# A change to a kernel

A Trainium2 kernel in Tile for eight cores. Each change is traced through the code before it is run; then its result is given, and at the end why.

## The inputs

From the reference program:

~~~python
D_MODEL = 1024
BATCH = 1
SEQ = 1024
DEPTH = 2
CHUNK = 64
HEAD_DIM = 64
A_Q_HEADS = 8
A_KV_HEADS = 2
A_WINDOW = 128
A_WINDOW_CHUNKS = A_WINDOW // CHUNK
B_HEADS = 8
SB_BLOCK = 128
C_HEADS = 16
C_LEFT_CHUNKS = 8
C_REL_CLIP = 256
C_REL_SIZE = (CHUNK - 1) + C_REL_CLIP + 1
T5_BUCKETS = 32
T5_MAX_DIST = 128
N_GROUPS = 4
EXPERTS_PER_GROUP = 8
N_EXPERTS = N_GROUPS * EXPERTS_PER_GROUP
D_EXPERT = 512
MOE_TOP_K = 2
MOE_BLOCK = 128
DEEPNORM_ALPHA = (2 * DEPTH) ** 0.25
DEEPNORM_BETA = (8 * DEPTH) ** -0.25
LN_EPS = 1e-5
NEG_INF = -1e30
N_EVEN = (DEPTH + 1) // 2
N_ODD = DEPTH // 2
A_Q_W = A_Q_HEADS * HEAD_DIM
A_KV_W = A_KV_HEADS * HEAD_DIM
B_W = B_HEADS * HEAD_DIM
AB_SPLIT_SIZES = (A_Q_W, A_KV_W, A_KV_W, B_W, B_W, B_W)
AB_IN = sum(AB_SPLIT_SIZES)
AB_OUT = A_Q_W + B_W
C_W = C_HEADS * HEAD_DIM
kernel_name = "hybrid_swa_stickbreak_chunkattn_hmoe"
_drawn_inputs = setup_float32
def setup_float32(seed: int = 0) -> dict:
    key = jax.random.key(0)
    ks = jax.random.split(key, 18)
    f32 = jnp.float32
    nrm = lambda k, shape, sc: jax.random.normal(k, shape, f32) * sc
    return {
        "x": nrm(ks[0], (BATCH, SEQ, D_MODEL), 1.0),
        "ab_w_in": nrm(ks[1], (N_EVEN, D_MODEL, AB_IN), D_MODEL ** -0.5),
        "ab_w_out": nrm(ks[2], (N_EVEN, AB_OUT, D_MODEL), AB_OUT ** -0.5 * DEEPNORM_BETA),
        "ab_sinks": nrm(ks[3], (N_EVEN, A_Q_HEADS), 0.5),
        "t5_bias": nrm(ks[4], (T5_BUCKETS, A_Q_HEADS), 0.5),
        "c_w_in": nrm(ks[5], (N_ODD, D_MODEL, 3 * C_W), D_MODEL ** -0.5),
        "c_w_out": nrm(ks[6], (N_ODD, C_W, D_MODEL), C_W ** -0.5 * DEEPNORM_BETA),
        "c_rel_bias": nrm(ks[7], (N_ODD, C_HEADS, C_REL_SIZE), 0.5),
        "ln_gain": 1.0 + nrm(ks[8], (DEPTH, 2, D_MODEL), 0.02),
        "ln_bias": nrm(ks[9], (DEPTH, 2, D_MODEL), 0.02),
        "moe_w_group": nrm(ks[10], (DEPTH, D_MODEL, N_GROUPS), D_MODEL ** -0.5),
        "moe_b_group": nrm(ks[11], (DEPTH, N_GROUPS), 0.01),
        "moe_w_router": nrm(ks[12], (DEPTH, N_GROUPS, D_MODEL, EXPERTS_PER_GROUP), D_MODEL ** -0.5),
        "moe_b_router": nrm(ks[13], (DEPTH, N_GROUPS, EXPERTS_PER_GROUP), 0.01),
        "moe_w_gate": nrm(ks[14], (DEPTH, N_EXPERTS, D_MODEL, D_EXPERT), D_MODEL ** -0.5),
        "moe_w_up": nrm(ks[15], (DEPTH, N_EXPERTS, D_MODEL, D_EXPERT), D_MODEL ** -0.5),
        "moe_w_down": nrm(ks[16], (DEPTH, N_EXPERTS, D_EXPERT, D_MODEL), D_EXPERT ** -0.5 * DEEPNORM_BETA),
    }
def setup_float32(seed=0):
    import zlib
    import numpy as np
    out = dict(_drawn_inputs(seed))
    spreads = {}
    factors = {'ab_sinks': 25.416,
     'c_rel_bias': 2.957,
     'moe_b_group': 17.033,
     'moe_b_router': 7.258,
     't5_bias': 2.956}
    for name, (base, spread) in spreads.items():
        noise = np.random.default_rng([zlib.crc32(name.encode()), seed]).standard_normal(out[name].shape)
        drawn = base * np.exp(spread * noise) if base else spread * noise
        out[name] = jnp.asarray(drawn.astype(out[name].dtype))
    for name, factor in factors.items():
        out[name] = (out[name] * factor).astype(out[name].dtype)
    return out
def setup_inputs():
    return {k: jnp.asarray(v).astype(jnp.bfloat16) for k, v in setup_float32(0).items()}
~~~

## The kernel

This version passes the check below. Parts that the changes do not touch are left out, as marked.

~~~python
import numpy as np
import ml_dtypes
import concourse.bass as bass
import concourse.tile as tile
from concourse import mybir
from concourse.kernels.custom_comms.mesh import (
    tile_mesh_allgather_device,
    tile_mesh_alltoall_device,
    tile_mesh_einops_device,
)
ACT = mybir.ActivationFunctionType
ALU = mybir.AluOpType
AX = mybir.AxisListType
BF = mybir.dt.bfloat16
F32 = mybir.dt.float32
F16 = mybir.dt.float16
U32 = mybir.dt.uint32
RG = [list(range(8))]
NEG = -1e30
ALPHA = float((2 * 2) ** 0.25)
EPS = 1e-5
IA = 1.0 / ALPHA
C = 24
NE = 4
M = NE * C
def input_shard_spec():
    return {}
def _t5_bucket(rel):
    nb, max_exact = 16, 8
    ret = np.where(rel > 0, nb, 0)
    n = np.abs(rel)
    nf = np.maximum(n, 1).astype(np.float32)
    large = max_exact + (
        np.log(nf / np.float32(max_exact)) / np.float32(np.log(128 / max_exact)) * np.float32(nb - max_exact)
    ).astype(np.int32)
    large = np.minimum(large, nb - 1)
    return ret + np.where(n < max_exact, n, large)
def _constants():
    p = np.arange(128)
    ident = np.eye(128)
    tri = -(p[:, None] >= p[None, :]).astype(np.float32)
    nones = -np.ones((128, 128))
    upper = (p[:, None] < p[None, :]).astype(np.float32)
    anti = (p[:, None] + p[None, :] == 127).astype(np.float32)
    onehot = np.zeros((128, 384))
    r = np.arange(383)
    onehot[_t5_bucket(r - 255), r] = 1.0
    return np.concatenate([ident, tri, nones, upper, anti, onehot], axis=1).astype(ml_dtypes.bfloat16)
def kernel(tc, ins, outs):
# ... lines 50 to 53 left out
    def enter(guard):
        obj = guard.__enter__()
        ctx.append(guard)
        return obj
    const = enter(tc.sbuf_pool(name="const", bufs=1))
# ... lines 59 to 62 left out
    wide = [None]
    def open_wide(name):
        wide[0] = tc.psum_pool(name=name, bufs=1)
        return wide[0].__enter__()
    def close_wide():
        wide[0].__exit__(None, None, None)
    psum = [open_wide("wide0")]
    def pbank(shape, dtype=F32, name="pbank"):
        return psum1.tile(shape, dtype, name=name, tag="b1", bufs=2)
    def pbig(shape, dtype=F32, name="pbig"):
        return psum[0].tile(shape, dtype, name=name, tag="big", bufs=3)
    def after(inst, *others):
        for o in others:
            tc.add_manual_dep(
                inst.ins,
                o.ins.name,
                mybir.DependencyInfo(mybir.DependencyClass.Sync, mybir.DependencyReason.DATA),
                reason="bulk loads behind the small ones",
            )
    def act_set(name, pin=True):
        ins_ = nc.scalar.preload_act_table_set(name)
        if pin:
            tc.keep_in_program_order(ins_)
        return ins_
    def warm(n, scratch=None):
        if scratch is None:
            scratch = pbank([128, 512], name="warm")[:]
        for _ in range(n):
            nc.tensor.matmul(scratch, lhsT=zero[:], rhs=cst[:, 0:512], start=True, stop=True, skip_group_check=True)
    act_set("softplus")
    flip = [0]
    fence = []
    def evac(dst, src, scale=None):
        flip[0] ^= 1
        if flip[0]:
            if scale is None:
                nc.vector.tensor_copy(dst, src)
            else:
                nc.vector.tensor_scalar_mul(dst, src, scale)
        elif scale is None:
            nc.scalar.copy(dst, src)
        else:
            nc.scalar.mul(dst, src, scale)
    cst = const.tile([128, 1024], BF, name="cst")
    nc.sync.dma_start(out=cst[:], in_=nc.inline_tensor(_constants(), name="cst_table")[:, :])
    ident, tri, nones, upper, anti = (cst[:, i * 128 : (i + 1) * 128] for i in range(5))
    oh5 = cst[0:32, 640 : 640 + 383]
    zero = const.tile([128, 128], BF, name="zero")
    nc.vector.memset(zero[:], 0.0)
    dram = enter(tc.tile_pool(name="dram", bufs=1, space=bass.MemoryType.DRAM))
    ph0 = tc.sbuf_pool(name="ph0", bufs=1)
    p0 = ph0.__enter__()
    wo = p0.tile([128, 8, 1024], BF, name="wo")
    qkvt = [p0.tile([128, 1024], BF, name=n) for n in ("qT", "kT")] + [p0.tile([128, 8, 128], BF, name="v")]
    yT = p0.tile([128, 1024], BF, name="yT")
# ... lines 118 to 120 left out
    xT = p0.tile([128, 8, 1024], BF, name="xT")
    wqk = p0.tile([128, 8, 384], BF, name="wqk")
    ph0x = tc.sbuf_pool(name="ph0x", bufs=1)
    p0 = ph0x.__enter__()
    xin = p0.tile([128, 8, 1024], BF, name="xin")
    w_ab = ins["ab_w_in"][0].rearrange("(t p) n -> p t n", p=128)
    kvh = pid // 4
    def load_x(lo, hi):
        for t in range(lo, hi):
            nc.sync.dma_start(out=xin[:, t, :], in_=x_in[0, t * 128 : (t + 1) * 128, :])
    def load_wab(*cols):
        for dst, src in cols:
            nc.sync.dma_start(out=wqk[:, :, dst : dst + 64], in_=w_ab[:, :, bass.ds(src, 64)])
    load_x(0, 4)
    load_wab((0, pid * 64), (64, pid * 64 + 768), (128, kvh * 64 + 512), (192, pid * 64 + 1280))
    load_x(4, 8)
    load_wab((256, kvh * 64 + 640), (320, pid * 64 + 1792))
    xown = const.tile([128, 1024], BF, name="xown")
    nc.sync.dma_start(out=xown[:], in_=x_in[0, bass.ds(pid * 128, 128), :])
    sink = const.tile([128, 1], BF, name="sink")
    nc.gpsimd.dma_start(out=sink[:], in_=ins["ab_sinks"][0:1, bass.ds(pid, 1)].partition_broadcast(128))
    t5c = const.tile([32, 1], BF, name="t5c")
    nc.gpsimd.dma_start(out=t5c[:], in_=ins["t5_bias"][:, bass.ds(pid, 1)])
    rel = const.tile([128, 2, 3], BF, name="rel")
    for h in range(2):
        for kt in range(3):
            n = 128 if kt < 2 else 64
            nc.gpsimd.dma_start(
                out=rel[0:n, h, kt : kt + 1],
                in_=ins["c_rel_bias"][0, bass.ds(pid * 2 + h, 1), kt * 128 : kt * 128 + n].rearrange("o n -> n o"),
            )
    t5b = const.tile([32, 128], BF, name="t5b")
    nc.gpsimd.tensor_copy(t5b[:], t5c[:].to_broadcast([32, 128]))
    sinkf = const.tile([128, 1], F32, name="sinkf")
    nc.gpsimd.tensor_copy(sinkf[:], sink[:])
    wr = const.tile([128, 2, 8, 40], BF, name="wr")
    rb = const.tile([1, 2, 40], BF, name="rb")
    ones1 = const.tile([1, 128], BF, name="ones1")
    nc.vector.memset(ones1[:], 1.0)
    nc.vector.memset(wr[:, :, :, 4:8], 0.0)
    nc.vector.memset(rb[:, :, 4:8], NEG)
    for l in range(2):
        nc.sync.dma_start(out=wr[:, l, :, 0:4], in_=ins["moe_w_group"][l].rearrange("(t p) g -> p t g", p=128))
        for g in range(4):
            nc.sync.dma_start(
                out=wr[:, l, :, 8 + 8 * g : 16 + 8 * g],
                in_=ins["moe_w_router"][l, g].rearrange("(t p) e -> p t e", p=128),
            )
        nc.sync.dma_start(out=rb[:, l, 0:4], in_=ins["moe_b_group"][l : l + 1, :])
        nc.sync.dma_start(out=rb[:, l, 8:40], in_=ins["moe_b_router"][l : l + 1].rearrange("o g e -> o (g e)"))
    w1 = const.tile([128, 8, 384], BF, name="w1")
    w_c = ins["c_w_in"][0].rearrange("(t p) n -> p t n", p=128)
    nhalf = const.tile([128, 1], F32, name="nhalf")
    nc.vector.memset(nhalf[:], -0.5)
    iota = const.tile([128, 8 * M], F16, name="iota")
    nc.gpsimd.iota(iota[:], pattern=[[1, 8 * M]], base=0, channel_multiplier=0, allow_small_or_imprecise_dtypes=True)
    lnt = {}
    def load_ln(l, *behind):
        for nm in ("ln_gain", "ln_bias"):
            lnt[nm] = keep.tile([128, 2, 1024], BF, name=nm)
            dma = nc.sync.dma_start(
                out=lnt[nm][:].rearrange("p k n -> p (k n)"),
                in_=ins[nm][l : l + 1].rearrange("o k n -> o (k n)").partition_broadcast(128),
            )
            after(dma, *behind)
    load_ln(0)
    def expert_weights(nm, l, e):
        return ins[nm][l, bass.ds(e, 1)].rearrange("o (t p) f -> p (o t) f", p=128)
    def load_weights(l, experts, *behind, parts=3):
        tiles = []
        for e in experts:
            g = pools[e // 2].tile([128, 8, 512], BF, name="wg", tag="wg")
            u = pools[e // 2].tile([128, 8, 512], BF, name="wu", tag="wu")
            d = pools[e // 2].tile([128, 4, 1024], BF, name="wd", tag="wd")
            tiles.append((g, u, d))
            load_parts(l, e, tiles[-1], (0, 1, 2)[:parts], *behind)
        return tiles
    def load_parts(l, e, tiles, which, *behind):
        for k in which:
            nm = ("moe_w_gate", "moe_w_up", "moe_w_down")[k]
            dma = nc.sync.dma_start(out=tiles[k][:], in_=expert_weights(nm, l, e * 8 + pid))
            after(dma, *behind)
    def toeplitz(name, vec, width, n):
        buf = dram.tile([128, width], BF, name=name + "_d")
        nc.sync.dma_start(out=buf[:], in_=vec)
        res = const.tile([128, n], BF, name=name)
        b = buf[:]
        src = bass.AP(b.tensor, b.offset + 127, [[width - 1, 128], [1, n]])
        fence.append(nc.sync.dma_start(out=res[:], in_=src))
        return res
    qdone = [None]
    def project_qk(tiles, w, h, rhs_of, which=(0, 1)):
        for i, dst in [(k, tiles[k]) for k in which]:
            ps = pbank([128, 512])
            for d in range(8):
                nc.tensor.matmul(
                    ps[:], lhsT=w[:, d, i * 128 : (i + 1) * 128], rhs=rhs_of(d, h), start=d == 0, stop=d == 7
                )
            if i == 0:
                qdone[0] = nc.scalar.mul(dst[:, h * 512 : (h + 1) * 512], ps[:], 0.125)
            else:
                nc.vector.tensor_copy(dst[:, h * 512 : (h + 1) * 512], ps[:])
    def project_v(tiles, w, lhs_of):
        for t2 in range(2):
            ps = pbank([128, 4, 128])
            for t in range(4):
                for d in range(8):
                    nc.tensor.matmul(
                        ps[:, t, :], lhsT=lhs_of(d, t2 * 4 + t), rhs=w[:, d, 256:384], start=d == 0, stop=d == 7
                    )
            evac(tiles[2][:, t2 * 4 : t2 * 4 + 4, :], ps[:])
    def transpose_x(t2):
        pt = pbig([128, 2, 8, 128], BF, name="pt")
        for t in range(2):
            for d in range(8):
                nc.tensor.transpose(pt[:, t, d, :], xin[:, 2 * t2 + t, d * 128 : (d + 1) * 128], ident)
        for t in range(2):
            o = (2 * t2 + t) * 128
            evac(xT[:, :, o : o + 128], pt[:, t])
    def bias_a():
        pv = pbank([128, 383])
        nc.tensor.matmul(pv[:], lhsT=t5b[:], rhs=oh5, start=True, stop=True)
        vec5 = p0.tile([128, 383], BF, name="vec5")
        nc.vector.tensor_copy(vec5[:], pv[:])
        biasA = toeplitz("biasA", vec5[:], 383, 256)
        nc.gpsimd.memset(biasA[0:64, 0:64], NEG)
        nc.gpsimd.memset(biasA[0:64, 192:256], NEG)
        nc.gpsimd.memset(biasA[64:128, 0:128], NEG)
        negt = const.tile([128, 128], BF, name="negt")
        nc.vector.memset(negt[:], NEG)
        return biasA, negt
    biasC = []
    def bias_c():
        for h in range(2):
            vecc = keep.tile([128, 767], BF, name=f"vecc{h}")
            pv2 = pbank([128, 320])
            for kt in range(3):
                n = 128 if kt < 2 else 64
                relb = keep.tile([128, 128], BF, name=f"relb{h}{kt}")
                nc.gpsimd.tensor_copy(relb[0:n, :], rel[0:n, h, kt : kt + 1].to_broadcast([n, 128]))
                r0 = 702 - 128 * kt - (n - 1) - 383
                nc.tensor.matmul(
                    pv2[:, r0 : r0 + n], lhsT=relb[0:n, :], rhs=anti[0:n, 128 - n : 128], start=True, stop=True
                )
            nc.vector.tensor_copy(vecc[:, 383:703], pv2[:])
            nc.vector.tensor_copy(vecc[:, 0:383], vecc[:, 383:384].to_broadcast([128, 383]))
            nc.vector.memset(vecc[:, 703:767], 0.0)
            bc = toeplitz(f"biasC{h}", vecc[:], 767, 640)
            nc.gpsimd.memset(bc[0:64, 576:640], NEG)
            nc.gpsimd.memset(bc[64:128, 0:64], NEG)
            biasC.append(bc)
    x_cols = lambda d, h: xT[:, d, h * 512 : (h + 1) * 512]
    v = qkvt[2]
    vps = []
    def v_tile(t):
        if t % 4 == 0:
            vps.append(pbank([128, 4, 128], name="vps"))
        for d in range(8):
            nc.tensor.matmul(
                vps[-1][:, t % 4, :],
                lhsT=xT[:, d, t * 128 : (t + 1) * 128],
                rhs=wqk[:, d, 256:384],
                start=d == 0,
                stop=d == 7,
            )
        if t % 4 == 3:
            nc.vector.tensor_copy(v[:, t - 3 : t + 1, :], vps[-1][:])
    with tc.manual_schedule(engines={mybir.EngineType.PE, mybir.EngineType.DVE, mybir.EngineType.Activation}):
        transpose_x(0)
        transpose_x(1)
        project_qk(qkvt, wqk, 0, x_cols, (0,))
        transpose_x(2)
        project_qk(qkvt, wqk, 0, x_cols, (1,))
        transpose_x(3)
        for t in range(4):
            v_tile(t)
        biasA, negt = bias_a()
        project_qk(qkvt, wqk, 1, x_cols)
    qT, kT, v = qkvt
    for k in range(2):
        nc.sync.dma_start(
            out=wo[64 * k : 64 * k + 64, :, :],
            in_=ins["ab_w_out"][0, 512 * k : 512 * k + 512, :].rearrange("(r p) n -> p r n", p=64),
        )
    weights = load_weights(0, (0,), *fence) + load_weights(0, (1,), *fence, parts=2)
    ph0x.__exit__(None, None, None)
    ph0b = tc.sbuf_pool(name="ph0b", bufs=1)
    p0 = ph0b.__enter__()
    def scores_b(kb, between=()):
        W = 1024 - 128 * kb
        z = pbig([128, 1024], name="z")
        pieces = [(a, min(512, W - a)) for a in range(0, W, 512)]
        between = list(between)
        for a, n in pieces:
            if between:
                between.pop(0)()
            nc.tensor.matmul(
                z[:, a : a + n],
                lhsT=kT[64:128, kb * 128 : (kb + 1) * 128],
                rhs=qT[64:128, kb * 128 + a : kb * 128 + a + n],
                start=True,
                stop=False,
                skip_group_check=True,
            )
        for f in between:
            f()
        return W, z, pieces
    sp = [None] * 8
    tails = [None] * 8
    wB = [None] * 8
    def b_softplus(kb):
        W, z, pieces = scores_b(kb)
        s = p0.tile([128, W], BF, name=f"sp{kb}")
        nc.scalar.activation(s[:], z[:, 0:W], ACT.Softplus)
        nc.gpsimd.tensor_tensor(s[:, 0:128], s[:, 0:128], upper, op=ALU.mult)
        sp[kb] = s
        if kb < 7:
            tail = p0.tile([128, W - 128], BF, name=f"tail{kb}")
            if kb < 6:
                nc.vector.tensor_add(tail[:, 128:], sp[kb + 1][:, 128:], tails[kb + 1][:])
            nc.vector.tensor_copy(tail[:, 0:128], sp[kb + 1][:, 0:128])
            tails[kb] = tail
    def b_weights(kb, i2=None):
        if i2 is None:
            W, z, pieces = scores_b(kb)
        else:
            ps = pbank([128, 2, 256], name="psA")
            W, z, pieces = scores_b(kb, [lambda j=j: a_scores(ps, 2 * i2 + j, j) for j in range(2)])
            a_softmax(ps, i2)
        for a, n in pieces:
            nc.tensor.matmul(
                z[:, a : a + n], lhsT=tri, rhs=sp[kb][:, a : a + n], start=False, stop=kb == 7, skip_group_check=True
            )
        for a, n in pieces:
            lo = max(a, 128)
            if lo < a + n:
                nc.tensor.matmul(
                    z[:, lo : a + n],
                    lhsT=nones,
                    rhs=tails[kb][:, lo - 128 : a + n - 128],
                    start=False,
                    stop=True,
                    skip_group_check=True,
                )
        w = p0.tile([128, W], BF, name=f"wB{kb}")
        nc.scalar.activation(w[:], z[:, 0:W], ACT.Exp)
        nc.vector.tensor_tensor(w[:, 0:128], w[:, 0:128], upper, op=ALU.mult)
        wB[kb] = w
    pob = []
    def b_values_start():
        for h in range(2):
            pob.append(pbank([128, 512], name=f"pob{h}"))
    def b_values(kb):
        base = kb * 128
        for h in range(2):
            lo, hi = max(base, h * 512), (h + 1) * 512
            if lo < hi:
                nc.tensor.matmul(
                    pob[h][64:128, lo - h * 512 : 512],
                    lhsT=v[:, kb, 64:128],
                    rhs=wB[kb][:, lo - base : hi - base],
                    start=kb == 4 * h + 3,
                    stop=kb == 0,
                    skip_group_check=True,
                )
    mx = p0.tile([128, 8], F32, name="mx")
    nmx = p0.tile([128, 8], F32, name="nmx")
    sums = p0.tile([128, 8], F32, name="sums")
    esk = p0.tile([128, 8], F32, name="esk")
    pA = p0.tile([128, 8, 256], BF, name="pA")
    def a_scores(ps, i, j):
        lo = 0 if i else 128
        nc.tensor.matmul(
            ps[:, j, lo:256],
            lhsT=qT[0:64, i * 128 : (i + 1) * 128],
            rhs=kT[0:64, (i - 1) * 128 + lo : (i + 1) * 128],
            start=j == 0,
            stop=False,
            skip_group_check=True,
        )
    def a_softmax(ps, i2):
        for j in range(2):
            i = 2 * i2 + j
            if i == 0:
                nc.tensor.matmul(ps[:, j, 0:128], lhsT=ident, rhs=negt[:], start=False, stop=True, skip_group_check=True)
            lo = 0 if i else 128
            nc.tensor.matmul(
                ps[:, j, lo:256], lhsT=ident, rhs=biasA[:, lo:256], start=False, stop=True, skip_group_check=True
            )
        s2 = slice(2 * i2, 2 * i2 + 2)
        nc.vector.reduce_max(out=mx[:, s2], in_=ps[:], axis=AX.X)
        nc.vector.tensor_scalar(nmx[:, s2], mx[:, s2], sinkf[:], -1.0, op0=ALU.max, op1=ALU.mult)
        for j in range(2):
            i = 2 * i2 + j
            nc.scalar.activation(
                pA[:, i, :], ps[:, j, :], ACT.Exp, bias=nmx[:, i : i + 1], scale=1.0, accum_out=sums[:, i : i + 1]
            )
        nc.scalar.activation(esk[:, s2], nmx[:, s2], ACT.Exp, bias=sinkf[:], scale=1.0)
        nc.vector.tensor_add(sums[:, s2], sums[:, s2], esk[:, s2])
        nc.vector.reciprocal(sums[:, s2], sums[:, s2])
        for j in range(2):
            i = 2 * i2 + j
            nc.vector.tensor_scalar_mul(pA[:, i, :], pA[:, i, :], sums[:, i : i + 1])
    def a_transpose(i4):
        pt = pbank([128, 4, 2, 128], BF, name="ptA")
        for j in range(4):
            i = 4 * i4 + j
            for k in range(2):
                nc.tensor.transpose(pt[:, j, k, :], pA[:, i, k * 128 : (k + 1) * 128], ident)
        ptS = p0.tile([128, 4, 2, 128], BF, name="ptS", tag="ptS", bufs=2)
        nc.vector.tensor_copy(ptS[:], pt[:])
        return ptS
    def a_values(i4, ptS):
        po = pbank([128, 512], name="poA")
        for j in range(4):
            i = 4 * i4 + j
            dst = po[0:64, j * 128 : (j + 1) * 128]
            if i > 0:
                nc.tensor.matmul(dst, lhsT=v[:, i - 1, 0:64], rhs=ptS[:, j, 0, :], start=True, stop=False)
            nc.tensor.matmul(dst, lhsT=v[:, i, 0:64], rhs=ptS[:, j, 1, :], start=i == 0, stop=True)
        nc.vector.tensor_scalar_mul(yT[0:64, i4 * 512 : (i4 + 1) * 512], po[0:64, :], IA)
    with tc.manual_schedule(engines={mybir.EngineType.PE, mybir.EngineType.Activation}):
        for kb in (7, 6, 5, 4):
            b_softplus(kb)
        v_tile(4)
        b_softplus(3)
        v_tile(5)
        b_softplus(2)
        v_tile(6)
        b_softplus(1)
        v_tile(7)
        b_softplus(0)
        bias_c()
        act_set("exp_and_others", False)
        b_weights(7, 0)
        b_weights(6, 1)
        b_weights(5, 2)
        b_weights(4, 3)
        pt0 = a_transpose(0)
        b_weights(3)
        a_values(0, pt0)
        pt1 = a_transpose(1)
        b_weights(2)
        a_values(1, pt1)
        b_values_start()
        for kb in (7, 6, 5, 4, 3):
            b_values(kb)
        b_weights(1)
        b_values(2)
        b_weights(0)
        b_values(1)
        b_values(0)
        nc.vector.tensor_scalar_mul(yT[64:128, 0:512], pob[0][64:128, :], IA)
        nc.scalar.mul(yT[64:128, 512:1024], pob[1][64:128, :], IA)
    projected = [None]
    def a2a_and_project(y, wo_tile, resid):
        yR = keep.tile([128, 8, 128], BF, name="yR")
        tile_mesh_alltoall_device(
            tc, yR[:], y[:].rearrange("p (s f) -> p s f", s=8), replica_groups=RG
        )
        mix = []
        with tc.manual_schedule(engines={mybir.EngineType.PE}):
            warm(9, pbig([128, 1024], name="warm")[:, 0:512])
            for h in range(2):
                m = pbank([128, 512], name="mix")
                cols = slice(h * 512, (h + 1) * 512)
                nc.tensor.matmul(m[:], lhsT=ident, rhs=resid[:, cols], start=True, stop=False)
                for r in range(8):
                    mm = nc.tensor.matmul(m[:], lhsT=yR[:, r, :], rhs=wo_tile[:, r, cols], start=False, stop=r == 7)
                    projected[0] = mm
                mix.append(m)
            warm(8, pbig([128, 1024], name="warm")[:, 0:512])
        return mix
    def layer_norm(mix, li):
        gain, shift = lnt["ln_gain"][:, li % 2, :], lnt["ln_bias"][:, li % 2, :]
        stats = keep.tile([128, 2, 6], F32, name="ln_st")
        for h in range(2):
            nc.vector.bn_stats(stats[:, h, :], mix[h][:])
        mv = keep.tile([128, 2], F32, name="ln_mv")
        nc.vector.bn_aggr(mv[:], stats[:])
        rstd = keep.tile([128, 1], F32, name="ln_rs")
        nc.vector.tensor_scalar_add(rstd[:], mv[:, 1:2], EPS / (ALPHA * ALPHA))
        nc.gpsimd.tensor_tensor(rstd[:], rstd[:], nhalf[:], op=ALU.pow)
        tmp = keep.tile([128, 1024], F32, name="ln_t")
        yb = keep.tile([128, 1024], BF, name="ln_b", bufs=2)
        c0, c1 = slice(0, 512), slice(512, 1024)
        for c, m in ((c0, mix[0]), (c1, mix[1])):
            nc.vector.scalar_tensor_tensor(tmp[:, c], m[:], mv[:, 0:1], gain[:, c], op0=ALU.subtract, op1=ALU.mult)
        for c in (c0, c1):
            nc.vector.scalar_tensor_tensor(yb[:, c], tmp[:, c], rstd[:], shift[:, c], op0=ALU.mult, op1=ALU.add)
        return yb
    def transpose_tokens(pool, yb, name):
        yt = pool.tile([128, 8, 128], BF, name=name)
        for h in range(2):
            pt = pbank([128, 4, 128], BF, name="ptT")
            for d in range(4):
                o = (4 * h + d) * 128
                nc.tensor.transpose(pt[:, d, :], yb[:, o : o + 128], ident)
            if h == 0:
                nc.scalar.copy(yt[:, 0:4, :], pt[:])
            else:
                nc.vector.tensor_copy(yt[:, 4:8, :], pt[:])
        return yt
    slot0 = const.tile([128, 32], F32, name="slot0")
# ... lines 525 to 528 left out
    def overflow(pool, l, xb, xt, wt, idx, wts2, V2, cnt):
        I32 = mybir.dt.int32
        g, u, dn = wt
        cmax = pool.tile([1, 1], F32, name="cmax")
        nc.vector.reduce_max(out=cmax[:], in_=cnt[0:1].rearrange("p s e -> p (s e)"), axis=AX.X)
        cmi = pool.tile([1, 1], I32, name="cmi")
        nc.vector.tensor_copy(cmi[:], cmax[:])
        top = nc.values_load(cmi[0:1, 0:1], min_val=0, max_val=128, skip_runtime_bounds_check_because="a count of 128 tokens")
        with tc.If(top > C, preferred_fallthrough_block=False):
            over = pool.tile([128, 32], F32, name="over")
            nc.vector.tensor_sub(over[:], V2[:], slot0[:])
            nc.vector.tensor_scalar(over[:], over[:], float(C), None, op0=ALU.is_ge)
            wov = pool.tile([128, 34], F32, name="wov")
            junk2 = pool.tile([128, 32], F32, name="junk2")
# ... lines 543 to 551 left out
            extra = pool.tile([128, 1024], F32, name="extra")
            nc.vector.tensor_copy(extra[:], xb[:])
            hO = pool.tile([128, 4, 128], BF, name="hO")
            sgO = pool.tile([128, 128], BF, name="sgO")
            left = pool.tile([1, 34], I32, name="left")
            nc.vector.memset(left[:], 0)
            nc.vector.tensor_copy(left[0:1, 0:32].rearrange("p (e s) -> p s e", e=NE), cnt[0:1])
            with tc.For_i(0, 32, 1) as ex:
# ... lines 560 to 586 left out
                wsh = pool.tile([128, 33], F32, name="wsh")
                nc.vector.tensor_copy(wsh[:], wov[:, 1:34])
                nc.vector.tensor_copy(wov[:, 0:33], wsh[:])
                lsh = pool.tile([1, 33], I32, name="lsh")
# ... lines 591 to 593 left out
    def moe(pool, l, xb, wts):
        half = 4 * M
        xs = [pool.tile([128, 8, half], BF, name=f"xs{k}") for k in range(2)]
        xr = [pool.tile([128, 8, half], BF, name=f"xr{k}") for k in range(2)]
        cnt = pool.tile([16, 8, NE], BF, name="cnt")
        cnr = pool.tile([16, 8, NE], BF, name="cnr")
        P = pool.tile([128, 8 * M], BF, name="P")
        P2 = pool.tile([128, 8 * M], BF, name="P2")
        Ps = pool.tile([128, 8 * M], BF, name="Ps")
        g8 = pool.tile([128, 8], F32, name="g8")
        pen = pool.tile([128, 4], F32, name="pen")
        em = pool.tile([128, 4, 8], F32, name="em")
        t8 = pool.tile([128, 8], F32, name="t8")
        ti = pool.tile([128, 8], U32, name="ti")
        E = pool.tile([128, 32], BF, name="E")
        idx = pool.tile([128, 2], F32, name="idx")
        V = pool.tile([128, 32], F32, name="V")
        V2 = pool.tile([128, 32], F32, name="V2")
        slot = pool.tile([128, 2], F32, name="slot")
        junk = pool.tile([128, 2, 32], F32, name="junk")
        ngm = pool.tile([128, 2], F32, name="ngm")
        gs = pool.tile([128, 1], F32, name="gs")
        ge = pool.tile([128, 4], F32, name="ge")
        e1 = pool.tile([128, 1], F32, name="e1")
        wts2 = pool.tile([128, 2], F32, name="wts2")
        den = pool.tile([128, 1], F32, name="den")
        V_ = nc.vector
        with tc.manual_schedule(
            engines={mybir.EngineType.PE, mybir.EngineType.DVE, mybir.EngineType.Activation}
        ):
# ... lines 624 to 689 left out
            V_.reciprocal(den[:], den[:])
            V_.tensor_scalar_mul(wts2[:, 0:1], den[:], IA)
            V_.tensor_mul(wts2[:, 1:2], wts2[:, 0:1], e1[:])
            Pw = pool.tile([128, 8 * M], BF, name="Pw")
            V_.tensor_scalar(Pw[:], P[:], wts2[:, 0:1], None, op0=ALU.mult)
            V_.tensor_scalar(P2[:], P2[:], wts2[:, 1:2], None, op0=ALU.mult)
            Po = pool.tile([128, 8 * M], BF, name="Po")
            parts = []
# ... lines 698 to 702 left out
            most = pool.tile([1, NE], F32, name="most")
            nc.vector.reduce_max(out=most[:], in_=cnr[0:1].rearrange("p s e -> p e s"), axis=AX.X)
            rows_i = pool.tile([1, NE], mybir.dt.int32, name="rows_i")
            nc.vector.tensor_scalar(rows_i[:], most[:], float(C), 1.0, op0=ALU.min, op1=ALU.max)
            PT = pool.tile([128, 2, NE, 128], BF, name="PT")
# ... lines 708 to 713 left out
        rec = [pool.tile([128, NE, 1024], BF, name="rec0"), pool.tile([64, NE, 1024], BF, name="rec1")]
        hTs = {}
        acc3 = []
        def gate_up(e, m2):
            g, u, dn = wts[e]
            if m2 == 0:
                hTs[e] = pool.tile([128, 4, 8 * C], BF, name="hT", tag="hT", bufs=2)
# ... lines 721 to 734 left out
            if e == 0 and m2 == 0:
                load_parts(l, 2, wts[2], (2,), gate)
                wts.extend(load_weights(l, (3,), gate))
                if l == 0:
                    for i in range(3):
                        src = w_c[:, :, bass.ds(pid * 128 + 1024 * i, 128)]
                        after(nc.sync.dma_start(out=w1[:, :, i * 128 : (i + 1) * 128], in_=src), gate)
            sg = pool.tile([128, 2, 8, C], BF, name="sg", tag="sg", bufs=2)
            nc.scalar.activation(sg[:], pgt, ACT.Silu)
# ... lines 744 to 750 left out
        def send(e, k, ob):
            tile_mesh_einops_device(
                tc,
                rec[k][:, e, :],
                ob[:],
                rearrange="R (S k) d -> S (R k) d",
                sizes={"S": 8},
                replica_groups=RG,
                stream=f"back{e % 2}{k}",
            )
        def down(e):
# ... lines 762 to 772 left out
            ob = pool.tile([128, 1024], BF, name="ob", tag="ob", bufs=2)
# ... lines 774 to 787 left out
            ob2 = pool.tile([64, 1024], BF, name="ob2", tag="ob2", bufs=2)
# ... lines 789 to 799 left out
        with tc.manual_schedule(engines={mybir.EngineType.PE}):
            for k in range(3):
                acc3.append(pbig([128, 1024], name=f"acc{k}"))
                for h in range(2):
                    nc.tensor.matmul(acc3[k][:, 512 * h : 512 * h + 512], lhsT=zero[:], rhs=cst[:, 0:512], start=True, stop=True)
            warm(5, acc3[2][:, 0:512])
            for e in range(NE):
                nc.tensor.move_shape(
# ... lines 808 to 817 left out
            def combine(e, h):
                for k, rows in ((0, 128), (1, 64)):
                    nc.tensor.matmul(
                        mix[h],
                        lhsT=PT[0:rows, k, e, :],
                        rhs=rec[k][:, e, halves[h]],
                        start=e == 0 and k == 0,
                        stop=False,
                        skip_group_check=True,
                    )
# ... lines 828 to 845 left out
    ph0a.__exit__(None, None, None)
    ph0.__exit__(None, None, None)
    pools[1] = enter(tc.sbuf_pool(name="wpool2", bufs=2))
    load_parts(0, 1, weights[1], (2,), projected[0])
    weights.extend(load_weights(0, (2,), projected[0], parts=2))
    x1b = layer_norm(acc, 0)
    with tc.sbuf_pool(name="moe0", bufs=1) as mp:
        acc = moe(mp, 0, x1b, weights)
    x2b = layer_norm(acc, 1)
    with tc.sbuf_pool(name="ph1", bufs=1) as p1:
        x2T = transpose_tokens(p1, x2b, "x2T")
        xall = p1.tile([128, 8, 8, 128], BF, name="xall")
# ... lines 858 to 864 left out
        tiles1 = [p1.tile([128, 1024], BF, name=n) for n in ("qT1", "kT1")] + [p1.tile([128, 8, 128], BF, name="v1")]
# ... lines 866 to 870 left out
        wo1 = p1.tile([128, 8, 1024], BF, name="wo1")
        dma = nc.sync.dma_start(out=wo1[:], in_=ins["c_w_out"][0].rearrange("(r p) n -> p r n", p=128))
        after(dma, qdone[0])
        load_ln(1, qdone[0])
        weights = load_weights(1, (0,), qdone[0]) + load_weights(1, (1,), qdone[0], parts=2)
        yT1 = p1.tile([128, 1024], BF, name="yT1")
        ytok = p1.tile([128, 8, 128], BF, name="ytok")
        state = {}
        qz = p1.tile([128, 1024], BF, name="qz")
        nc.vector.memset(qz[0:64, :], 0.0)
        nc.gpsimd.tensor_copy(qz[64:128, :], qT[64:128, :])
        def c_scores(i):
            nk = min(i, 4) + 1
            W, k0, t0 = 128 * nk, 128 * (5 - nk), i - nk + 1
            ps = psum[0].tile([128, 1536], F32, name="psC", tag="pair", bufs=2)
            base = (0, 1024 if W <= 512 else 896)
            def part(h, a, b, bias):
                hs = slice(64 * h, 64 * h + 64)
                q = qT
                if W == 640 and h == 1 and a == 0:
                    hs, q = slice(0, 128), qz
                nc.tensor.matmul(
                    ps[:, base[h] + a : base[h] + b],
                    lhsT=ident if bias else q[hs, i * 128 : (i + 1) * 128],
                    rhs=biasC[h][:, k0 + a : k0 + b] if bias else kT[hs, t0 * 128 + a : t0 * 128 + b],
                    start=not bias,
                    stop=bias,
                    skip_group_check=True,
                )
            if W <= 512:
                part(0, 0, W, False)
                part(1, 0, W, False)
                part(0, 0, W, True)
                part(1, 0, W, True)
            else:
                part(0, 0, 512, False)
                part(1, 128, 640, False)
                part(0, 512, 640, False)
                part(0, 0, 512, True)
                part(0, 512, 640, True)
                part(1, 0, 128, False)
                part(1, 128, 640, True)
                part(1, 0, 128, True)
            nm = p1.tile([128, 2], F32, name="nm", tag="nm", bufs=4)
            sm = p1.tile([128, 2], F32, name="sm", tag="sm", bufs=4)
            pbs = []
            for h in range(2):
                sl = slice(base[h], base[h] + W)
                nc.vector.reduce_max(out=nm[:, h : h + 1], in_=ps[:, sl], axis=AX.X, negate=True)
                pb = p1.tile([128, 640], BF, name="pb", tag="pb", bufs=6)
                nc.scalar.activation(
                    pb[:, 0:W], ps[:, sl], ACT.Exp, bias=nm[:, h : h + 1], scale=1.0, accum_out=sm[:, h : h + 1]
                )
                pbs.append(pb)
            state[i] = (pbs, sm)
        def c_transpose(i, h):
# ... lines 927 to 934 left out
            pts = p1.tile([128, 5, 128], BF, name="pts", tag="pts", bufs=4)
# ... lines 936 to 956 left out
        close_wide()
        psum[0] = open_wide("wide1")
        with tc.manual_schedule(engines={mybir.EngineType.PE, mybir.EngineType.Activation}):
            act_set("exp_and_others", False)
# ... lines 961 to 970 left out
        psum[0] = open_wide("wide2")
        acc = a2a_and_project(yT1, wo1, x2b)
        load_parts(1, 1, weights[1], (2,), projected[0])
        weights.extend(load_weights(1, (2,), projected[0], parts=2))
    x3b = layer_norm(acc, 2)
    with tc.sbuf_pool(name="moe1", bufs=1) as mp:
        acc = moe(mp, 1, x3b, weights)
    x4b = layer_norm(acc, 3)
    with tc.sbuf_pool(name="fin", bufs=1) as fp:
        fin = fp.tile([128, 8, 1024], BF, name="fin")
# ... lines 981 to 987 left out
~~~

## The check

Each version is built for the chip and then run in the instruction-level simulator with its race detector on. The run must end, and the outputs must be finite and agree with the reference within bounds. A version can fail by a data race, a semaphore race, a deadlock, NaN or inf, wrong values, a read of memory that it has not written, or a refusal by the build. The simulator fills memory that was never written with NaN and refuses most reads of bytes that still belong to an earlier tile. Tile gives a tile its slot at its first write; tiles of one tag take their slots in the order in which the code first writes them, while other ready work may be reordered; a deadlock over slots is found when the kernel is built.

## Change 1, to the kernel above

~~~diff
--- before.py
+++ after.py
@@ -88,7 +88,9 @@
         if scratch is None:
             scratch = pbank([128, 512], name="warm")[:]
         for _ in range(n):
-            nc.tensor.matmul(scratch, lhsT=zero[:], rhs=cst[:, 0:512], start=True, stop=True, skip_group_check=True)
+            nc.tensor.matmul(scratch, lhsT=zero[:, 0:128], rhs=zero[:], start=True, stop=True, skip_group_check=True)
+    zero = const.tile([128, 512], BF, name="zero")
+    nc.vector.memset(zero[:], 0.0)
     act_set("softplus")
     flip = [0]
     fence = []
@@ -104,11 +106,14 @@
         else:
             nc.scalar.mul(dst, src, scale)
     cst = const.tile([128, 1024], BF, name="cst")
-    nc.sync.dma_start(out=cst[:], in_=nc.inline_tensor(_constants(), name="cst_table")[:, :])
+    table = nc.inline_tensor(_constants(), name="cst_table")
+    def load_constants(lo, hi):
+        nc.sync.dma_start(out=cst[:, lo:hi], in_=table[:, lo:hi])
+    load_constants(0, 128)
     ident, tri, nones, upper, anti = (cst[:, i * 128 : (i + 1) * 128] for i in range(5))
     oh5 = cst[0:32, 640 : 640 + 383]
-    zero = const.tile([128, 128], BF, name="zero")
-    nc.vector.memset(zero[:], 0.0)
+    maskn = const.tile([128, 128], BF, name="maskn")
+    nc.vector.tensor_scalar(maskn[:], upper, -1.0, -NEG, op0=ALU.add, op1=ALU.mult)
     dram = enter(tc.tile_pool(name="dram", bufs=1, space=bass.MemoryType.DRAM))
     ph0 = tc.sbuf_pool(name="ph0", bufs=1)
     p0 = ph0.__enter__()
@@ -132,6 +137,7 @@
         for dst, src in cols:
             nc.sync.dma_start(out=wqk[:, :, dst : dst + 64], in_=w_ab[:, :, bass.ds(src, 64)])
     load_x(0, 4)
+    load_constants(128, 1024)
     load_wab((0, pid * 64), (64, pid * 64 + 768), (128, kvh * 64 + 512), (192, pid * 64 + 1280))
     load_x(4, 8)
     load_wab((256, kvh * 64 + 640), (320, pid * 64 + 1792))
@@ -159,15 +165,21 @@
     nc.vector.memset(ones1[:], 1.0)
     nc.vector.memset(wr[:, :, :, 4:8], 0.0)
     nc.vector.memset(rb[:, :, 4:8], NEG)
-    for l in range(2):
-        nc.sync.dma_start(out=wr[:, l, :, 0:4], in_=ins["moe_w_group"][l].rearrange("(t p) g -> p t g", p=128))
+    def load_router(l, *behind):
+        dmas = [nc.sync.dma_start(out=wr[:, l, :, 0:4], in_=ins["moe_w_group"][l].rearrange("(t p) g -> p t g", p=128))]
         for g in range(4):
-            nc.sync.dma_start(
-                out=wr[:, l, :, 8 + 8 * g : 16 + 8 * g],
-                in_=ins["moe_w_router"][l, g].rearrange("(t p) e -> p t e", p=128),
-            )
-        nc.sync.dma_start(out=rb[:, l, 0:4], in_=ins["moe_b_group"][l : l + 1, :])
-        nc.sync.dma_start(out=rb[:, l, 8:40], in_=ins["moe_b_router"][l : l + 1].rearrange("o g e -> o (g e)"))
+            dmas.append(
+                nc.sync.dma_start(
+                    out=wr[:, l, :, 8 + 8 * g : 16 + 8 * g],
+                    in_=ins["moe_w_router"][l, g].rearrange("(t p) e -> p t e", p=128),
+                )
+            )
+        dmas.append(nc.sync.dma_start(out=rb[:, l, 0:4], in_=ins["moe_b_group"][l : l + 1, :]))
+        dmas.append(
+            nc.sync.dma_start(out=rb[:, l, 8:40], in_=ins["moe_b_router"][l : l + 1].rearrange("o g e -> o (g e)"))
+        )
+        for dma in dmas:
+            after(dma, *behind)
     w1 = const.tile([128, 8, 384], BF, name="w1")
     w_c = ins["c_w_in"][0].rearrange("(t p) n -> p t n", p=128)
     nhalf = const.tile([128, 1], F32, name="nhalf")
@@ -183,7 +195,6 @@
                 in_=ins[nm][l : l + 1].rearrange("o k n -> o (k n)").partition_broadcast(128),
             )
             after(dma, *behind)
-    load_ln(0)
     def expert_weights(nm, l, e):
         return ins[nm][l, bass.ds(e, 1)].rearrange("o (t p) f -> p (o t) f", p=128)
     def load_weights(l, experts, *behind, parts=3):
@@ -286,29 +297,34 @@
         if t % 4 == 3:
             nc.vector.tensor_copy(v[:, t - 3 : t + 1, :], vps[-1][:])
     with tc.manual_schedule(engines={mybir.EngineType.PE, mybir.EngineType.DVE, mybir.EngineType.Activation}):
+        warm(8)
         transpose_x(0)
         transpose_x(1)
-        project_qk(qkvt, wqk, 0, x_cols, (0,))
+        biasA, negt = bias_a()
+        project_qk(qkvt, wqk, 0, x_cols)
         transpose_x(2)
-        project_qk(qkvt, wqk, 0, x_cols, (1,))
         transpose_x(3)
-        for t in range(4):
-            v_tile(t)
-        biasA, negt = bias_a()
+        v_tile(0)
+        v_tile(1)
         project_qk(qkvt, wqk, 1, x_cols)
+        act_set("softplus", False)
     qT, kT, v = qkvt
     for k in range(2):
-        nc.sync.dma_start(
+        dma = nc.sync.dma_start(
             out=wo[64 * k : 64 * k + 64, :, :],
             in_=ins["ab_w_out"][0, 512 * k : 512 * k + 512, :].rearrange("(r p) n -> p r n", p=64),
         )
-    weights = load_weights(0, (0,), *fence) + load_weights(0, (1,), *fence, parts=2)
+        if k:
+            after(dma, *fence)
+    load_ln(0, *fence)
+    load_router(0, *fence)
+    weights = load_weights(0, (0,), *fence, parts=2)
     ph0x.__exit__(None, None, None)
     ph0b = tc.sbuf_pool(name="ph0b", bufs=1)
     p0 = ph0b.__enter__()
-    def scores_b(kb, between=()):
+    def scores_b(kb, between=(), pool=pbig):
         W = 1024 - 128 * kb
-        z = pbig([128, 1024], name="z")
+        z = pool([128, 1024], name="z")
         pieces = [(a, min(512, W - a)) for a in range(0, W, 512)]
         between = list(between)
         for a, n in pieces:
@@ -324,15 +340,15 @@
             )
         for f in between:
             f()
+        nc.tensor.matmul(z[:, 0:128], lhsT=ident, rhs=maskn[:], start=False, stop=True, skip_group_check=True)
         return W, z, pieces
     sp = [None] * 8
     tails = [None] * 8
     wB = [None] * 8
-    def b_softplus(kb):
-        W, z, pieces = scores_b(kb)
+    def b_softplus(kb, between=()):
+        W, z, pieces = scores_b(kb, between)
         s = p0.tile([128, W], BF, name=f"sp{kb}")
         nc.scalar.activation(s[:], z[:, 0:W], ACT.Softplus)
-        nc.gpsimd.tensor_tensor(s[:, 0:128], s[:, 0:128], upper, op=ALU.mult)
         sp[kb] = s
         if kb < 7:
             tail = p0.tile([128, W - 128], BF, name=f"tail{kb}")
@@ -340,13 +356,10 @@
                 nc.vector.tensor_add(tail[:, 128:], sp[kb + 1][:, 128:], tails[kb + 1][:])
             nc.vector.tensor_copy(tail[:, 0:128], sp[kb + 1][:, 0:128])
             tails[kb] = tail
-    def b_weights(kb, i2=None):
-        if i2 is None:
-            W, z, pieces = scores_b(kb)
-        else:
-            ps = pbank([128, 2, 256], name="psA")
-            W, z, pieces = scores_b(kb, [lambda j=j: a_scores(ps, 2 * i2 + j, j) for j in range(2)])
-            a_softmax(ps, i2)
+    def pz(shape, name):
+        return psum[0].tile(shape, F32, name=name, tag="z", bufs=2)
+    def b_weights(kb):
+        W, z, pieces = scores_b(kb, (), pz)
         for a, n in pieces:
             nc.tensor.matmul(
                 z[:, a : a + n], lhsT=tri, rhs=sp[kb][:, a : a + n], start=False, stop=kb == 7, skip_group_check=True
@@ -364,23 +377,19 @@
                 )
         w = p0.tile([128, W], BF, name=f"wB{kb}")
         nc.scalar.activation(w[:], z[:, 0:W], ACT.Exp)
-        nc.vector.tensor_tensor(w[:, 0:128], w[:, 0:128], upper, op=ALU.mult)
         wB[kb] = w
     pob = []
-    def b_values_start():
-        for h in range(2):
-            pob.append(pbank([128, 512], name=f"pob{h}"))
     def b_values(kb):
         base = kb * 128
         for h in range(2):
             lo, hi = max(base, h * 512), (h + 1) * 512
             if lo < hi:
                 nc.tensor.matmul(
-                    pob[h][64:128, lo - h * 512 : 512],
+                    pob[0][64:128, lo:hi],
                     lhsT=v[:, kb, 64:128],
                     rhs=wB[kb][:, lo - base : hi - base],
-                    start=kb == 4 * h + 3,
-                    stop=kb == 0,
+                    start=kb == 0,
+                    stop=kb == 4 * h + 3,
                     skip_group_check=True,
                 )
     mx = p0.tile([128, 8], F32, name="mx")
@@ -398,7 +407,7 @@
             stop=False,
             skip_group_check=True,
         )
-    def a_softmax(ps, i2):
+    def a_bias(ps, i2):
         for j in range(2):
             i = 2 * i2 + j
             if i == 0:
@@ -410,6 +419,8 @@
         s2 = slice(2 * i2, 2 * i2 + 2)
         nc.vector.reduce_max(out=mx[:, s2], in_=ps[:], axis=AX.X)
         nc.vector.tensor_scalar(nmx[:, s2], mx[:, s2], sinkf[:], -1.0, op0=ALU.max, op1=ALU.mult)
+    def a_exp(ps, i2):
+        s2 = slice(2 * i2, 2 * i2 + 2)
         for j in range(2):
             i = 2 * i2 + j
             nc.scalar.activation(
@@ -439,39 +450,61 @@
                 nc.tensor.matmul(dst, lhsT=v[:, i - 1, 0:64], rhs=ptS[:, j, 0, :], start=True, stop=False)
             nc.tensor.matmul(dst, lhsT=v[:, i, 0:64], rhs=ptS[:, j, 1, :], start=i == 0, stop=True)
         nc.vector.tensor_scalar_mul(yT[0:64, i4 * 512 : (i4 + 1) * 512], po[0:64, :], IA)
+    def a_pair(i2):
+        ps = pbank([128, 2, 256], name="psA")
+        return ps, [lambda j=j: a_scores(ps, 2 * i2 + j, j) for j in range(2)]
     with tc.manual_schedule(engines={mybir.EngineType.PE, mybir.EngineType.Activation}):
-        for kb in (7, 6, 5, 4):
+        for kb in (7, 6, 5):
             b_softplus(kb)
+        v_tile(2)
+        v_tile(3)
+        b_softplus(4)
         v_tile(4)
+        v_tile(5)
         b_softplus(3)
-        v_tile(5)
+        v_tile(6)
         b_softplus(2)
-        v_tile(6)
-        b_softplus(1)
         v_tile(7)
-        b_softplus(0)
-        bias_c()
+        psA = []
+        for kb, i2 in ((1, 0), (0, 1)):
+            ps, parts = a_pair(i2)
+            b_softplus(kb, parts)
+            a_bias(ps, i2)
+            psA.append(ps)
+        close_wide()
+        psum[0] = open_wide("wideB")
         act_set("exp_and_others", False)
-        b_weights(7, 0)
-        b_weights(6, 1)
-        b_weights(5, 2)
-        b_weights(4, 3)
+        a_exp(psA[0], 0)
+        a_exp(psA[1], 1)
+        b_weights(0)
+        b_weights(1)
+        for i2 in (2, 3):
+            ps, parts = a_pair(i2)
+            for f in parts:
+                f()
+            a_bias(ps, i2)
+            a_exp(ps, i2)
+        pob.append(psum[0].tile([128, 1024], F32, name="pob", tag="pob", bufs=1))
+        b_values(0)
         pt0 = a_transpose(0)
+        b_weights(2)
+        a_values(0, pt0)
+        b_values(1)
         b_weights(3)
-        a_values(0, pt0)
         pt1 = a_transpose(1)
-        b_weights(2)
+        b_values(2)
+        b_weights(4)
         a_values(1, pt1)
-        b_values_start()
-        for kb in (7, 6, 5, 4, 3):
+        b_values(3)
+        nc.vector.tensor_scalar_mul(yT[64:128, 0:512], pob[0][64:128, 0:512], IA)
+        b_weights(5)
+        b_weights(6)
+        b_weights(7)
+        for kb in (4, 5, 6, 7):
             b_values(kb)
-        b_weights(1)
-        b_values(2)
-        b_weights(0)
-        b_values(1)
-        b_values(0)
-        nc.vector.tensor_scalar_mul(yT[64:128, 0:512], pob[0][64:128, :], IA)
-        nc.scalar.mul(yT[64:128, 512:1024], pob[1][64:128, :], IA)
+        nc.scalar.mul(yT[64:128, 512:1024], pob[0][64:128, 512:1024], IA)
+    close_wide()
+    psum[0] = open_wide("wideC")
     projected = [None]
     def a2a_and_project(y, wo_tile, resid):
         yR = keep.tile([128, 8, 128], BF, name="yR")
@@ -480,7 +513,9 @@
         )
         mix = []
         with tc.manual_schedule(engines={mybir.EngineType.PE}):
-            warm(9, pbig([128, 1024], name="warm")[:, 0:512])
+            if not biasC:
+                bias_c()
+            warm(6, pbig([128, 1024], name="warm")[:, 0:512])
             for h in range(2):
                 m = pbank([128, 512], name="mix")
                 cols = slice(h * 512, (h + 1) * 512)
@@ -690,7 +725,7 @@
             V_.reciprocal(den[:], den[:])
             V_.tensor_scalar_mul(wts2[:, 0:1], den[:], IA)
             V_.tensor_mul(wts2[:, 1:2], wts2[:, 0:1], e1[:])
-            Pw = pool.tile([128, 8 * M], BF, name="Pw")
+            Pw = Ps
             V_.tensor_scalar(Pw[:], P[:], wts2[:, 0:1], None, op0=ALU.mult)
             V_.tensor_scalar(P2[:], P2[:], wts2[:, 1:2], None, op0=ALU.mult)
             Po = pool.tile([128, 8 * M], BF, name="Po")
@@ -733,9 +768,10 @@
                             stop=d == 7,
                         )
             if e == 0 and m2 == 0:
-                load_parts(l, 2, wts[2], (2,), gate)
+                load_parts(l, 2, wts[2], (1, 2), gate)
                 wts.extend(load_weights(l, (3,), gate))
                 if l == 0:
+                    load_router(1, gate)
                     for i in range(3):
                         src = w_c[:, :, bass.ds(pid * 128 + 1024 * i, 128)]
                         after(nc.sync.dma_start(out=w1[:, :, i * 128 : (i + 1) * 128], in_=src), gate)
@@ -801,7 +837,7 @@
             for k in range(3):
                 acc3.append(pbig([128, 1024], name=f"acc{k}"))
                 for h in range(2):
-                    nc.tensor.matmul(acc3[k][:, 512 * h : 512 * h + 512], lhsT=zero[:], rhs=cst[:, 0:512], start=True, stop=True)
+                    nc.tensor.matmul(acc3[k][:, 512 * h : 512 * h + 512], lhsT=zero[:, 0:128], rhs=zero[:], start=True, stop=True)
             warm(5, acc3[2][:, 0:512])
             for e in range(NE):
                 nc.tensor.move_shape(
@@ -846,8 +882,9 @@
     ph0a.__exit__(None, None, None)
     ph0.__exit__(None, None, None)
     pools[1] = enter(tc.sbuf_pool(name="wpool2", bufs=2))
-    load_parts(0, 1, weights[1], (2,), projected[0])
-    weights.extend(load_weights(0, (2,), projected[0], parts=2))
+    load_parts(0, 0, weights[0], (2,), projected[0])
+    weights.extend(load_weights(0, (1,), projected[0]))
+    weights.extend(load_weights(0, (2,), projected[0], parts=1))
     x1b = layer_norm(acc, 0)
     with tc.sbuf_pool(name="moe0", bufs=1) as mp:
         acc = moe(mp, 0, x1b, weights)
@@ -957,7 +994,7 @@
         close_wide()
         psum[0] = open_wide("wide1")
         with tc.manual_schedule(engines={mybir.EngineType.PE, mybir.EngineType.Activation}):
-            act_set("exp_and_others", False)
+            after(act_set("exp_and_others", False), qdone[0])
             c_scores(0)
             c_scores(1)
             for i in range(8):
@@ -971,7 +1008,7 @@
         psum[0] = open_wide("wide2")
         acc = a2a_and_project(yT1, wo1, x2b)
         load_parts(1, 1, weights[1], (2,), projected[0])
-        weights.extend(load_weights(1, (2,), projected[0], parts=2))
+        weights.extend(load_weights(1, (2,), projected[0], parts=1))
     x3b = layer_norm(acc, 2)
     with tc.sbuf_pool(name="moe1", bufs=1) as mp:
         acc = moe(mp, 1, x3b, weights)
~~~

### Trace

1. The diff, hunk by hunk.
- `warm`: the moving operand becomes `zero[:]`. `zero` grows to [128, 512] bf16 and is memset before `act_set`.
- Constants: `cst` is loaded in two parts, `load_constants(0, 128)` and later `load_constants(128, 1024)`. New `maskn` [128, 128] is computed on VectorE from `upper`.
- Loads: the second constants load sits after `load_x(0, 4)`. `load_router` wraps the router DMAs with fences. `load_ln(0)` and half of `wo` go behind `fence`.
- First schedule: `warm(8)` is added, `bias_a` moves earlier, V tiles 2 and 3 move later, and a table set is preloaded.
- `scores_b`: gains a `pool` argument and a mask matmul `lhsT=ident, rhs=maskn[:]`. The multiplications by `upper` go from `b_softplus` and `b_weights`.
- `pz`: new PSUM tag "z", bufs 2. `pob` becomes one [128, 1024] tile, with `start` at kb 0.
- `a_softmax` splits into `a_bias` and `a_exp`. The schedule now runs kb from 0 up in the weights pass, with pools "wideB" and "wideC".
- `bias_c` moves into `a2a_and_project`, and the warm count there drops to 6.
- `Pw = Ps`. The parts of expert weights are loaded at other points. An `after` is added on the table load in layer 1.

2. `warm(8)` and `zero`. Does `zero` exist when `warm` runs? The memset stands before `act_set("softplus")`, and every call to `warm` comes later. The operands are `zero[:, 0:128]` (128 columns) and `zero[:]` (512 columns), and the output is 512 fp32, one 2 KiB bank. `nc.vector.memset(zero[:], 0.0)` writes all the bytes read, so this closes.

3. `maskn` and `upper`. The columns of `cst` are sliced by `cst[:, i * 128 : (i + 1) * 128] for i in range(5)`. `ident` is i = 0, columns 0 to 127. `upper` is i = 3, columns 384 to 511. Who writes columns 384 to 511 before this line?
The code order is:
- `load_constants(0, 128)`, a DMA to `cst[:, 0:128]`;
- `nc.vector.tensor_scalar(maskn[:], upper, -1.0, -NEG, op0=ALU.add, op1=ALU.mult)`, which reads `cst[:, 384:512]`;
- the declarations of `ph0`, `xin` and `w_ab`, then `load_x(0, 4)`;
- `load_constants(128, 1024)`, the DMA that writes 128 to 1023.

The only other write to `cst` was the old full load, and the hunk removes it. At the read, 256 bytes per partition at byte offset 768 have therefore had no writer.

4. Could the dependency tracker order the later DMA in front of the read? Tile derives its edges from the order in which instructions are traced. A read traced first and a write traced second make a write-after-read edge, so the DMA of columns 128 to 1023 waits for `tensor_scalar`, not the reverse. Reordering of ready work cannot invert that edge. Nothing in the printed code adds a dependency by hand: `after` is not called on either instruction. The `cst` tile already has its slot from the first DMA, so the address is valid while the bytes are untouched. No schedule gives `upper` its data before the read.

5. Consequence. The formula itself is sound: (1 − 1) · 1e30 = 0 where `upper` is 1, and (0 − 1) · 1e30 = −1e30 elsewhere. The simulator's fill of the unwritten input is NaN, so `maskn` would be NaN throughout if the read were let through. It is consumed in `nc.tensor.matmul(z[:, 0:128], lhsT=ident, rhs=maskn[:], start=False, ...)` for every kb. The first fault is the read in step 3. NaN on the way would only be its effect.

6. Other printed readers of columns 128 and up: `oh5` in `bias_a`, `anti` in `bias_c`, `tri` and `nones` in `b_weights`. All of these are traced after `load_constants(128, 1024)`. `transpose_x` needs only `ident`, from the first load. Only `maskn` is out of order.

7. Mask matmul in PSUM. In `scores_b`, the first piece runs with `start=True` on columns 0 to at least 127, so the mask with `start=False` adds onto set bits. In `b_weights`, `tri` and `nones` then add with `start=False`. The Trainium skill's PSUM page says that without `first_mm` a matmul accumulates where the bit is set. The order closes.

8. PSUM space in wideB. "z" takes 2 × 4 KiB, four banks, and `pob` two banks. "b1" has bufs 2 at one bank each. 4 + 2 + 2 = 8 banks, which is the whole memory. The wide pool had 3 × 2 = 6 banks before. The sum fits.

9. `b1` slots. Do `psA[0]`, `psA[1]` and the V tile deadlock? `vps[1]` is copied out at `v_tile(7)`, before the pairs. The two psA tiles then hold both slots until `a_exp`. The `b_weights(0)` and `b_weights(1)` between use tag "z", and the i2 = 2 pair follows both `a_exp` calls. Earlier, `vps[0]` is held across `project_qk(qkvt, wqk, 1, x_cols)`, whose two banks can take the other slot in turn, each freed by its evacuation. No cycle appears.

10. `pob` order. kb = 0 covers columns 0 to 511 and 512 to 1023 with `start=True`. kb = 3 writes 384 to 511 and finishes half 0, and kb = 4 to 7 write only half 1. The copy of half 0 follows `b_values(3)`, and `scalar.mul` of half 1 follows kb = 7. Tile orders these by the accesses, and each `wB[kb]` is made before its use.

11. `bias_c` in `a2a_and_project`: `if not biasC` makes it run once, in the first call, and layer 1 reads `biasC` later. `rel` and `anti` are written by then.

12. Weights: expert 0's down tile is first written by `load_parts(0, 0, weights[0], (2,), ...)`, before expert 1's. Expert 2's up and down come with `(1, 2)` in `gate_up`, partly left out, in front of expert 3. Tag order agrees.

13. `Pw = Ps`: earlier readers of `Ps` lie in left-out lines, so whether its old contents are needed later cannot be told. Tile would order the overwrite behind the traced readers.

14. Weighing. The order found in steps 3 and 4 holds on every schedule and sits near the start of the kernel, ahead of any layer work. The `Ps` alias is only an unseen possibility. The forecast is a read of `cst[:, 384:512]` before anything has written it, with NaN in `maskn` as the visible trail if the read itself is not what stops the run.

Verdict before the run: it reads memory that it has not written, or goes out of bounds (chance of passing: 3 in 100).

### Result

The version read memory that it had not written, or went out of bounds.

~~~text
concourse.bass_interp.WorkerFailure: Worker process crashed during simulation: 1 (exit code 1), 3 (exit code 1), 4 (exit code 1), 5 (exit code 1), 7 (exit code 1), 8 (exit code 1)
Worker 1 raised RuntimeError: Attempt to read data for sbuf tensor cst_119 (id: 7) accessed memory that's uninitialized
(The other workers' errors are in this exception's `raised`, and on stderr.)
~~~

## Trying a fix

Steps 3 and 4 found it: the message's `cst_119` is `cst`, whose columns 384 to 511 `maskn` reads before `load_constants(128, 1024)`. Six workers crashed; only worker 1's error is printed. A repair can place the read after that load; no other printed reader precedes it.

~~~diff
--- before.py
+++ after.py
@@ -114,5 +114,4 @@
     oh5 = cst[0:32, 640 : 640 + 383]
     maskn = const.tile([128, 128], BF, name="maskn")
-    nc.vector.tensor_scalar(maskn[:], upper, -1.0, -NEG, op0=ALU.add, op1=ALU.mult)
     dram = enter(tc.tile_pool(name="dram", bufs=1, space=bass.MemoryType.DRAM))
     ph0 = tc.sbuf_pool(name="ph0", bufs=1)
@@ -139,4 +138,5 @@
     load_x(0, 4)
     load_constants(128, 1024)
+    nc.vector.tensor_scalar(maskn[:], upper, -1.0, -NEG, op0=ALU.add, op1=ALU.mult)
     load_wab((0, pid * 64), (64, pid * 64 + 768), (128, kvh * 64 + 512), (192, pid * 64 + 1280))
     load_x(4, 8)
~~~

`tensor_scalar` is now traced after the DMA that writes `upper`, so Tile makes it wait for that load, and every mask matmul comes later. No tile is added, so space stays as built. The remaining risk is a fault hidden behind the early stop: softplus at −1e30, the `Pw = Ps` alias against left-out readers, or the new PSUM pools. Steps 7 to 12 hold on the printed code, so a pass is likely. Chance of passing: 87 in 100.

The patched version passed the check.

The run confirms that the order of the read and the second load was the fault; the patched version was not run on a chip. The patch cures it and adds only the order that the data needs: the mask now waits for the second load, and both parts of the split load stay. Putting `load_constants(128, 1024)` above the mask would also serve, but would place that load ahead of `load_x(0, 4)`. No run tested the other hunks alone.

## Why change 1 failed

The deciding rule is Tile's: it derives dependencies from the traced order, so a write traced after a read waits for that read and cannot supply it. In the kernel before the change, one DMA wrote all 1024 columns before any reader.

On a chip (not run) the mask would be computed from whatever bytes SBUF held, so scores would be wrong: real harm, by the code's order.

The trace in hindsight. Steps 3 and 4 decided it.

Step 13 rested on left-out lines; step 12 partly. The patched version keeps both, along with the wideB layout and the `pob` order, and the check passed with them in place.

To carry over. When one load of a constant table is split and part of it is moved later, check every reader of the moved columns, new ones above all, against the position of the second load in the code.
